# A change to a kernel

A Trainium2 kernel in Tile for eight cores. Each change is traced through the code before it is run; then its result is given, and at the end why.

## The inputs

From the reference program:

~~~python
D_MODEL = 2048
BATCH = 1
SEQ = 512
DEPTH = 1
CHUNK = 64
Q_BLOCK = 128
SB_HEAD_DIM = 64
SB_WIDTH = D_MODEL // 2
SB_HEADS = SB_WIDTH // SB_HEAD_DIM
CONV_GROUP_DIM = 64
CONV_WIDTH = D_MODEL // 4
CONV_GROUPS = CONV_WIDTH // CONV_GROUP_DIM
CONV_KERNEL = 31
SG_HEAD_DIM = 128
SG_WIDTH = D_MODEL // 4
SG_HEADS = SG_WIDTH // SG_HEAD_DIM
SG_CHUNK = 128
D_MIX = SB_WIDTH + CONV_WIDTH + SG_WIDTH
D_IN_PROJ = 3 * SB_WIDTH + 2 * CONV_WIDTH + 2 * SG_WIDTH
D_FF = ((8 * D_MODEL // 3 + 255) // 256) * 256
FFN_CONV_KERNEL = 3
EPS = 1e-6
kernel_name = 'hybrid_sb_conformer_sgmlp_block'
_first_inputs = setup_float32
_narrow_inputs = setup_float32
~~~

The reference program's inputs, by name, type and shape, before any split over the cores:

~~~text
x: bfloat16 [1, 512, 2048]
mix_norm: bfloat16 [1, 2048]
w_in: bfloat16 [1, 2048, 5120]
conv_w: bfloat16 [1, 31, 512]
conv_b: bfloat16 [1, 512]
conv_ln_g: bfloat16 [1, 512]
conv_ln_b: bfloat16 [1, 512]
sg_v_norm: bfloat16 [1, 512]
sg_w: bfloat16 [1, 4, 128, 128]
sg_b: bfloat16 [1, 4, 128]
merge_norm: bfloat16 [1, 2048]
w_out: bfloat16 [1, 2048, 2048]
ffn_norm: bfloat16 [1, 2048]
w_gate: bfloat16 [1, 2048, 5632]
w_up: bfloat16 [1, 2048, 5632]
ffn_conv_w: bfloat16 [1, 3, 5632]
ffn_conv_b: bfloat16 [1, 5632]
w_down: bfloat16 [1, 5632, 2048]
final_norm: bfloat16 [2048]
~~~

## The kernel

This version passes the check below. Parts that the changes do not touch are left out, as marked.

~~~python
from concourse import mybir
import concourse.bass as bass
from contextlib import ExitStack
BF = mybir.dt.bfloat16
F32 = mybir.dt.float32
F32R = mybir.dt.float32r
ACT = mybir.ActivationFunctionType
ALU = mybir.AluOpType
AX = mybir.AxisListType
ET = mybir.EngineType
EPS = 1e-6
KT = 16
CH = 256
# ... lines 14 to 29 left out
class Merge:
    LAT = 0.17
    def __init__(self, banks=8):
        self.free = {}
        self.events = {}
        self.chains = []
        self.banks = banks
    def add(self, prio, gen):
        self.chains.append([prio, len(self.chains), gen, 0.0, None, None])
    def _advance(self, c):
        while True:
            try:
                step = next(c[2])
            except StopIteration:
                return False
            if step[0] == "set":
                self.events[step[1]] = c[3]
            elif step[0] == "at":
                c[3] = max(c[3], step[1])
            elif step[0] == "lat":
                c[3] += step[1]
            elif step[0] == "free":
                self.banks += step[1]
            else:
# ... lines 54 to 90 stand in the diff
    nc = tc.nc
    out = outs[0]
    V, S, T, G, SY = nc.vector, nc.scalar, nc.tensor, nc.gpsimd, nc.sync
    groups = [list(range(8))]
    S.preload_act_table_set("natural_log_exp_and_others")
    pid = nc.partition_id()
    head = pid // 2
    par = pid % 2
    with tc.sbuf_pool(name="cst", bufs=1) as cp, tc.sbuf_pool(name="wts", bufs=1) as wp, \
            tc.sbuf_pool(name="act", bufs=1) as ap, tc.sbuf_pool(name="tmp", bufs=2) as tp, \
            tc.psum_pool(name="ps", bufs=8) as pp, ExitStack() as late:
        stg = ExitStack()
        sa = stg.enter_context(tc.sbuf_pool(name="sa", bufs=1))
        late.enter_context(tc.manual_schedule(engines={ET.PE, ET.Activation, ET.DVE, ET.Pool, ET.SP}))
# ... lines 105 to 157 stand in the diff
            if len(recent) >= 3:
                tc.add_manual_dep(d.ins, recent[-3].ins.name,
                                  mybir.DependencyInfo(mybir.DependencyClass.Sync, mybir.DependencyReason.DATA),
                                  reason="bound the bulk loads in flight")
# ... lines 162 to 167 stand in the diff
        wo = ins["w_out"]
        bulk(wo_b[:], wo[0, 1024:1536, :].rearrange("(p f) c -> p f c", f=4))
        bulk(wo_c[:], wo[0, 1536:2048, :].rearrange("(k p) c -> p k c", p=128))
        bulk(wo_a[:], wo[0, 0:1024, :].rearrange("(k p) c -> p k c", p=128))
# ... lines 172 to 179 stand in the diff
        G.memset(ident[:], 1.0)
        G.affine_select(out=ident[:], in_=ident[:], pattern=[[-1, 128]], compare_op=ALU.is_equal, fill=0.0, base=0, channel_multiplier=1)
        identf = cp.tile([128, 128], F32, name="identf")
        neg = cp.tile([128, 128], BF, name="neg")
        G.memset(neg[:], 0.0)
        G.affine_select(out=neg[:], in_=neg[:], pattern=[[1, 128]], compare_op=ALU.is_gt, fill=-1e38, base=0, channel_multiplier=-1)
        trif = sa.tile([128, 128], F32, name="trif")
        G.memset(trif[:], -1.0)
        G.affine_select(out=trif[:], in_=trif[:], pattern=[[-1, 128]], compare_op=ALU.is_ge, fill=0.0, base=0, channel_multiplier=1)
# ... lines 189 to 192 left out
        onesf = cp.tile([128, 128], F32, name="onesf")
# ... lines 194 to 206 left out
        G.affine_select(out=m8[:], in_=m8[:], pattern=[[-8, 16], [0, 8]], compare_op=ALU.is_ge, fill=0.0, base=0, channel_multiplier=1)
        G.affine_select(out=m8[:], in_=m8[:], pattern=[[8, 16], [0, 8]], compare_op=ALU.is_ge, fill=0.0, base=7, channel_multiplier=-1)
        epsc = cp.tile([128, 1], F32, name="epsc")
        G.memset(epsc[:], EPS)
        zeroc = cp.tile([128, 1], F32, name="zeroc")
        G.memset(zeroc[:], 0.0)
        sel8 = cp.tile([8, 128], BF, name="sel8")
# ... lines 214 to 221 stand in the diff
        sgwT = cp.tile([128, 128], BF, name="sgwT")
        fg = cp.tile([128, 256], F32, name="fg")
        hT = [sa.tile([128, KT, CH], BF, name=f"hT{c}") for c in range(2)]
        qT = [ap.tile([128, CH], BF, name=f"qT{c}") for c in range(2)]
        kT = [ap.tile([128, CH], BF, name=f"kT{c}") for c in range(2)]
        vv = [ap.tile([128, 2, 128], BF, name=f"vv{c}") for c in range(2)]
        ht = ap.tile([128, PAD + 256], BF, name="ht")
        G.memset(ht[:, 0:PAD], 0.0)
        pS = [ap.tile([128, CH], BF, name=f"pS{c}") for c in range(2)]
        pG = [ap.tile([128, 128], BF, name=f"pG{c}") for c in range(2)]
        pB = [ap.tile([64, CH], BF, name=f"pB{c}") for c in range(2)]
        dS = [ap.tile([128, 8, CH], BF, name=f"dS{c}") for c in range(2)]
        dG = [ap.tile([128, 8, 128], BF, name=f"dG{c}") for c in range(2)]
        dB = [ap.tile([128, 4, CH], BF, name=f"dB{c}") for c in range(2)]
# ... lines 236 to 238 left out
        cc = None
        sems = []
        def open_cc(n, dests):
            nonlocal cc, sems
            if cstack[0] is not None:
                cstack[0].close()
            cstack[0] = ExitStack()
            cc = cstack[0].enter_context(tc.collective(replica_groups=groups, sems=n, shared_outs=[t[:] for t in dests]))
            sems = list(cc.sems)
        def send(out_, src, **kw):
            s = sems.pop(0)
            inc = cc.remote_dma_broadcast_einops(out_, src, remote_sem=s, **kw)
            cc.wait_inc(s, inc, acquire=[out_])
# ... lines 252 to 263 stand in the diff
            yield ("D", 0.1)
            V.tensor_copy(gT[:], p[:, 0:16])
            yield ("free", 1)
            yield ("set", "gT")
            yield ("D", 0.5)
            V.tensor_copy(identf[:], ident[:])
            V.tensor_tensor(cbm[:], identf[:], bm[:], ALU.subtract)
            V.tensor_tensor(cmat[:], cbm[:, 0:64], cbm[:, 64:128], ALU.add)
            V.memset(coef[:], 0.0)
# ... lines 273 to 283 stand in the diff
            V.tensor_copy(coef[64:128, 1:32], cv_[64:128, r_cw + 30:r_cw - 1:-1])
            yield ("free", 1)
            yield ("P", 0.2, 1)
            p2 = ps("bps")
            T.matmul(p2[:, 0:1], lhsT=cbm[:], rhs=cv_[:, r_cb:r_cb + 1], start=True, stop=True)
            yield ("D", 1.1)
            V.tensor_copy(bcen[:], p2[:, 0:1])
            V.tensor_tensor(toep[:, 0:16, :], cmat[:].unsqueeze(1).to_broadcast([128, 16, 64]),
                            coef[:, 0:16].unsqueeze(2).to_broadcast([128, 16, 64]), ALU.mult)
            yield ("free", 1)
            yield ("D", 1.1)
# ... lines 295 to 301 stand in the diff
            yield ("D", 0.3)
            V.tensor_copy(sgwT[:], p3[:, 0:128])
# ... lines 304 to 358 stand in the diff
                if k4 == 0 and first:
                    p.append(ps(w))
                for k in range(k4, k4 + 4):
                    T.matmul(p[0][:, 0:n] if first else p[0][:, 128:128 + n],
                             lhsT=lhs(k), rhs=rhs(k), start=k == 0, stop=k == KT - 1)
        def proj(c, w, name):
            p = []
# ... lines 366 to 397 stand in the diff
            yield ("ev", *[f"{n}{i}" for n in "qk" for i in range(c + 1)])
            nb = 2 * c + 2
            width = [CH if i <= 2 * c else 128 for i in range(nb)]
            banks = [[0, 1]] if c == 0 else [[0, 1], [2, 3]]
            hp = slice(64 * h, 64 * h + 64)
# ... lines 403 to 468 left out
        def att_tail(c, st):
# ... lines 470 to 472 left out
            sq = tp.tile([128, CH], BF, name="asq", tag="sqb", bufs=3)
# ... lines 474 to 477 left out
            rs = tp.tile([128, CH], F32, name="ars", tag="t1", bufs=4)
            yield ("A", 0.75)
            rsqrt_(rs[:], mps[:, 0:CH], rs[:])
            yield ("D", 0.42)
            V.scalar_tensor_tensor(pS[c][:], ops[:, 0:CH], col(r_ms), rs[:], ALU.mult, ALU.mult)
# ... lines 483 to 500 stand in the diff
            yield ("free", 1)
            yield ("ev", "toep") if c == 0 else ("ev", "conv0")
            for m4 in range(4):
                yield ("P", 4 * mm(128)) if m4 else ("P", 4 * mm(128), 1)
# ... lines 505 to 510 left out
            sq = tp.tile([128, 128], BF, name="csq", tag="csq")
# ... lines 512 to 540 left out
            rsqrt_(rs2[:], m2[:, 0:128], rs2[:])
            yield ("D", 0.55)
            for o in range(2):
                V.scalar_tensor_tensor(pB[c][:, o:CH:2], yn[64 * o:64 * o + 64, :], cv_[64 * o:64 * o + 64, r_mc:r_mc + 1],
                                       rs2[64 * o:64 * o + 64, :], ALU.mult, ALU.mult)
# ... lines 546 to 575 stand in the diff
            ss = tp.tile([128, 2], F32, name="gss", tag="gss")
            S.activation(sq[:], g[:, 128:256], ACT.Square, accum_out=ss[:, 0:1])
            rsqrt_(ss[:, 1:2], ss[:, 0:1], ss[:, 0:1], 1.0 / 128)
            yield ("D", 0.26)
            vn = tp.tile([128, 128], BF, name="vn", tag="vn")
# ... lines 581 to 596 left out
            yield ("A", 0.5)
            rs = tp.tile([128, 128], F32, name="grs", tag="crs")
            rsqrt_(rs[:], m2[:, 0:128], rs[:])
            yield ("ev", "cc")
            yield ("D", 0.26)
# ... lines 602 to 608 stand in the diff
            sb = late.enter_context(tc.sbuf_pool(name="sb", bufs=1, reuse_waits="tile"))
            L = late_t
# ... lines 611 to 638 stand in the diff
                yield ("set", f"tx_{kind}{c}")
            yield ("ev", "st0", "st1")
            open_cc(4, L["dR"][:2] + L["dO"][:2])
            for kind, c in (("pt", 2), ("pt", 3), ("po", 2), ("po", 3)):
                yield ("ev", f"{kind}{c}")
# ... lines 644 to 646 left out
        def tx(kind, c):
# ... lines 648 to 655 left out
            elif kind == "pt":
                send(late_t["dR"][c][:], late_t["pt"][c][:].rearrange("p (b c) -> p b c", c=256),
                     rearrange="R (S t) b c -> S (t b) R c")
            else:
                send(late_t["dO"][c][:], po_t[c][:], repeat="R p c -> S p R c")
# ... lines 661 to 667 stand in the diff
                cs = slice(128 * m, 128 * m + 128)
                yield ("P", 10 * mm(CH), 1)
                p = ps("wop")
                pv = p[:, 0:CH]
                pw.append(p)
# ... lines 673 to 682 left out
            for m in range(2):
                cs = slice(128 * m, 128 * m + 128)
# ... lines 685 to 690 left out
            for m in range(2):
                yield ("A", 0.36)
                sq = tp.tile([128, CH], BF, name="wsq", tag="sqb", bufs=3)
# ... lines 694 to 697 left out
                V.tensor_scalar(L["pC"][c][:, 256 * m:256 * m + 256], pw[m][:, 0:CH], col(r_fn + m), None, ALU.mult)
# ... lines 699 to 704 left out
            V.tensor_copy(L["pC"][c][:, 512:514], sp[:, 0:2])
            V.tensor_tensor(L["pC"][c][:, 514:516], sp[:, 0:2], L["pC"][c][:, 512:514], ALU.subtract)
# ... lines 707 to 714 left out
            for t in range(2):
# ... lines 716 to 720 left out
                V.tensor_copy(L["x1t"][2 * c + t][:], p[:, 0:256])
                yield ("free", 1)
        def scale(c):
            L = late_t
            yield ("ev", f"tx_pC{c}")
            yield ("lat", 4.8)
# ... lines 727 to 733 stand in the diff
            for t in range(2):
                V.tensor_scalar(dg[:, 128 * t:128 * t + 128], identf[:], ss[:, t:t + 1], None, ALU.mult)
            yield ("P", 0.45, 1)
            p = ps("rsp")
            T.matmul(p[:, 0:CH], lhsT=onesf[:], rhs=dg[:], start=True, stop=True)
            yield ("D", 0.36)
            V.tensor_copy(L["rs2b"][c][:], p[:, 0:CH])
            yield ("free", 1)
# ... lines 742 to 747 stand in the diff
            yield ("lat", 4.6)
# ... lines 749 to 762 stand in the diff
                            if w is None:
                                lhs = L["wgu"][:, k, :]
                            else:
                                wt_, o = wslice(w, j)
                                lhs = wt_[:, k, o:o + 128]
                            T.matmul(gu[-1][:, 0:CH], lhsT=lhs, rhs=hk(k), start=k == 0, stop=k == KT - 1)
                fps[c, j] = gu
# ... lines 770 to 776 stand in the diff
                gu = fps[c, j]
                gpv = gu[0][0:n, 0:CH]
                upv = gu[1][:, 0:CH] if j < 5 else gu[0][64:128, 0:CH]
                rs = L["rs2b"][c]
                yield ("D", 0.5)
                gs = tp.tile([128, 2 + CH], F32, name="gs", tag="gs", bufs=3)
# ... lines 783 to 805 stand in the diff
            c = t // 2
            yield ("ev", f"act{c}")
            if t % 2:
# ... lines 809 to 820 stand in the diff
                fps["d", t, q] = p
                yield ("set", f"dq{t}{q}")
            yield ("set", f"dnp{t}")
        def down_post(t):
            L = late_t
            yield ("ev", "sb")
            pt = L["pt"][t]
# ... lines 828 to 838 left out
            V.tensor_tensor(pt[:, bass.ds(pid * 256, 256)], pt[:, bass.ds(pid * 256, 256)], L["x1t"][t][:], ALU.add)
            yield ("set", f"pt{t}")
            if t == 1:
                yield ("set", "dn1")
        def final(t):
# ... lines 844 to 853 stand in the diff
            S.activation(sq[:], p[:, 0:256], ACT.Square, accum_out=ss[:, 0:1])
# ... lines 855 to 861 stand in the diff
            yield ("D", 0.4)
            V.scalar_tensor_tensor(po[:], p[:, 0:256], ss[:, 1:2], fg[:], ALU.mult, ALU.mult)
            yield ("free", 2)
            yield ("set", f"po{t}")
            yield ("ev", f"tx_po{t}")
            yield ("lat", 3.5)
            yield ("S", 0.1)
            SY.dma_start(
                out=out[0, 128 * t:128 * t + 128, :].rearrange("(r t) (b c) -> (t b) r c", r=8, c=256),
                in_=L["dO"][t][:])
            yield ("set", f"st{t}")
# ... lines 873 to 889 stand in the diff
        mg.add(0, comm())
# ... lines 891 to 896 stand in the diff
            mg.add(16, up_post(c))
        for t in range(4):
            mg.add(25, down(t))
# ... lines 900 to 903 stand in the diff
~~~

## The check

Each version is built for the chip and then run in the instruction-level simulator with its race detector on. The run must end, and the outputs must be finite and agree with the reference within bounds. A version can fail by a data race, a semaphore race, a deadlock, NaN or inf, wrong values, a read of memory that it has not written, or a refusal by the build. The simulator fills memory that was never written with NaN and refuses most reads of bytes that still belong to an earlier tile. Tile gives a tile its slot at its first write; tiles of one tag take their slots in the order in which the code first writes them, while other ready work may be reordered; a deadlock over slots is found when the kernel is built.

## Change 1, to the kernel above

~~~diff
--- before.py
+++ after.py
@@ -54,37 +54,39 @@
                 c[4] = step
                 return True
     def run(self):
-        live = []
-        for c in self.chains:
-            if self._advance(c):
-                live.append(c)
+        live = [c for c in self.chains if self._advance(c)]
         while live:
-            best = None
-            for c in live:
+            cand = []
+            for c in list(live):
+                alive = True
+                while alive and c[4][0] == "ev" and all(e in self.events for e in c[4][1:]):
+                    c[3] = max([c[3]] + [self.events[e] for e in c[4][1:]])
+                    alive = self._advance(c)
+                if not alive:
+                    live.remove(c)
+                    continue
                 step = c[4]
                 if step[0] == "ev":
-                    if any(e not in self.events for e in step[1:]):
-                        continue
-                    t = max([c[3]] + [self.events[e] for e in step[1:]])
-                else:
-                    if len(step) > 2 and step[2] > self.banks:
-                        continue
-                    same = c[5] == "P" and step[0] == "P"
-                    t = max(c[3] if same else c[3] + self.LAT, self.free.get(step[0], 0.0))
-                key = (t, c[0], c[1])
-                if best is None or key < best[0]:
-                    best = (key, c)
-            assert best is not None, [(c[0], c[4]) for c in live]
-            c = best[1]
+                    continue
+                if len(step) > 2 and step[2] > self.banks - (c[0] >= 10) * (step[2] > 0):
+                    continue
+                same = c[5] == "P" and step[0] == "P"
+                t = max(c[3] if same else c[3] + self.LAT, self.free.get(step[0], 0.0))
+                cand.append((t, c[0], c[1], c))
+            if not live:
+                break
+            assert cand, [(c[0], c[4]) for c in live]
+            best = min(cand, key=lambda e: e[:3])
+            limit = best[0] + 0.6 * best[3][4][1]
+            best = min((e for e in cand if e[3][4][0] == best[3][4][0] and e[0] <= limit),
+                       key=lambda e: (e[1], e[0], e[2]))
+            t, c = best[0], best[3]
             step = c[4]
-            if step[0] == "ev":
-                c[3] = best[0][0]
-            else:
-                c[3] = best[0][0] + step[1]
-                self.free[step[0]] = c[3]
-                c[5] = step[0]
-                if len(step) > 2:
-                    self.banks -= step[2]
+            c[3] = t + step[1]
+            self.free[step[0]] = c[3]
+            c[5] = step[0]
+            if len(step) > 2:
+                self.banks -= step[2]
             if not self._advance(c):
                 live.remove(c)
 def kernel(tc, ins, outs):
@@ -105,53 +107,56 @@
         def ps(name, dt=F32, n=512):
             return pp.tile([128, n], dt, name=name, tag="ps")
         x_in, w_in = ins["x"], ins["w_in"]
-        xrow = [sa.tile([128, 2048], BF, name=f"xrow{t}") for t in range(4)]
+        xr = [sa.tile([128, 2048], BF, name=f"xrow{t}") for t in range(2)]
+        xrow = xr * 2
         stg0 = sa.tile([16, 128], BF, name="stg0")
-        stage = sa.tile([128, 128], BF, name="stage")
-        r_fn, r_ms, r_mg = 0, 2, 3
-        r_fw, r_fb, r_cw = 4, 22, 28
-        r_cb, r_lg, r_lb, r_mc = 59, 60, 61, 62
-        NR = 63
-        G.memset(stage[0:64, :], 0.0)
-        SY.dma_start(out=stg0[:], in_=ins["mix_norm"][0].rearrange("(k p) -> k p", p=128))
-        for t in range(2):
-            SY.dma_start(out=xrow[t][:], in_=x_in[0, 128 * t:128 * t + 128, :])
-        def load_w(name, *cols):
-            w = sa.tile([128, KT, 128], BF, name=name)
-            o = 0
-            for c, n in cols:
-                SY.dma_start(out=w[:, :, o:o + n], in_=w_in[0, :, bass.ds(c, n)].rearrange("(k p) c -> p k c", p=128))
-                o += n
-            return w
-        w_cv = load_w("w_cv", (pid * 64 + 3072, 64), (pid * 64 + 3584, 64))
-        SY.dma_start(out=stage[r_cw:r_cw + 31, 0:64], in_=ins["conv_w"][0])
-        for r, n in ((r_cb, "conv_b"), (r_lg, "conv_ln_g"), (r_lb, "conv_ln_b")):
-            SY.dma_start(out=stage[r:r + 1, 0:64], in_=ins[n][0:1, :])
-        SY.dma_start(out=stage[r_mc:r_mc + 1, 0:64], in_=ins["merge_norm"][0:1, bass.ds(pid * 64 + 1024, 64)])
-        SY.dma_start(out=stage[r_ms:r_ms + 1, :], in_=ins["merge_norm"][0:1, bass.ds(pid * 128, 128)])
-        SY.dma_start(out=stage[r_mg:r_mg + 1, :], in_=ins["merge_norm"][0:1, bass.ds(head * 128 + 1536, 128)])
+        stg1 = sa.tile([36, 64], BF, name="stg1")
+        stg2 = sa.tile([4, 128], BF, name="stg2")
+        stg3 = sa.tile([24, 128], BF, name="stg3")
         gv = cp.tile([128, 128], BF, name="gv")
         sgb = cp.tile([128, 128], BF, name="sgb")
         sgw = sa.tile([128, 128], BF, name="sgw")
         fg8 = sa.tile([8, 256], BF, name="fg8")
-        w_u = load_w("w_u", (head * 128 + 4096, 128))
-        SY.dma_start(out=gv[:], in_=ins["sg_v_norm"][0:1, bass.ds(head * 128, 128)].to_broadcast([128, 128]))
-        SY.dma_start(out=sgb[:], in_=ins["sg_b"][0, bass.ds(head, 1), :].to_broadcast([128, 128]))
-        SY.dma_start(out=sgw[:], in_=ins["sg_w"][0, bass.ds(head, 1), :, :].rearrange("o i j -> (o i) j"))
-        w_v = load_w("w_v", (head * 128 + 4608, 128))
-        SY.dma_start(out=stage[r_fn:r_fn + 2, :], in_=ins["ffn_norm"][0].rearrange("(k p) -> k p", p=128))
+        r_cw, r_cb, r_lg, r_lb, r_mc, NR = 1, 0, 32, 33, 34, 35
+        r_fn, r_ms, r_mg = 0, 2, 3
+        G.memset(stg3[:], 0.0)
+        def ld(out_, in_):
+            SY.dma_start(out=out_, in_=in_)
+        def ld_x(t):
+            ld(xrow[t][:], x_in[0, 128 * t:128 * t + 128, :])
+        def new_w(name):
+            return sa.tile([128, KT, 128], BF, name=name)
+        def ld_w(w, o, c, n):
+            ld(w[:, :, o:o + n], w_in[0, :, bass.ds(c, n)].rearrange("(k p) c -> p k c", p=128))
+        w_cv, w_q, w_k, w_u, w_v, w_vv = (new_w(f"w{i}") for i in range(6))
+        fcw, fcb = ins["ffn_conv_w"], ins["ffn_conv_b"]
+        ld_x(0)
+        ld(stg0[:], ins["mix_norm"][0].rearrange("(k p) -> k p", p=128))
+        ld(stg1[r_cw:r_cw + 31, :], ins["conv_w"][0])
+        ld_x(1)
+        ld(stg1[r_cb:r_cb + 1, :], ins["conv_b"][0:1, :])
+        ld(stg1[r_lg:r_lg + 1, :], ins["conv_ln_g"][0:1, :])
+        ld_w(w_cv, 0, pid * 64 + 3072, 64)
+        ld(stg1[r_lb:r_lb + 1, :], ins["conv_ln_b"][0:1, :])
+        ld_w(w_cv, 64, pid * 64 + 3584, 64)
+        ld(stg1[r_mc:r_mc + 1, :], ins["merge_norm"][0:1, bass.ds(pid * 64 + 1024, 64)])
+        ld_w(w_q, 0, pid * 128, 128)
+        ld(stg2[r_ms:r_ms + 1, :], ins["merge_norm"][0:1, bass.ds(pid * 128, 128)])
+        ld(stg2[r_mg:r_mg + 1, :], ins["merge_norm"][0:1, bass.ds(head * 128 + 1536, 128)])
+        ld_w(w_k, 0, pid * 128 + 1024, 128)
+        ld(stg2[r_fn:r_fn + 2, :], ins["ffn_norm"][0].rearrange("(k p) -> k p", p=128))
+        ld(sgw[:], ins["sg_w"][0, bass.ds(head, 1), :, :].rearrange("o i j -> (o i) j"))
+        ld_w(w_u, 0, head * 128 + 4096, 128)
+        ld(gv[:], ins["sg_v_norm"][0:1, bass.ds(head * 128, 128)].to_broadcast([128, 128]))
+        ld(sgb[:], ins["sg_b"][0, bass.ds(head, 1), :].to_broadcast([128, 128]))
+        ld_w(w_v, 0, head * 128 + 4608, 128)
+        ld_x(2)
+        ld_w(w_vv, 0, pid * 128 + 2048, 128)
         for k in range(3):
-            SY.dma_start(out=stage[r_fw + 6 * k:r_fw + 6 * k + 5, :],
-                         in_=ins["ffn_conv_w"][0, k, 0:640].rearrange("(j p) -> j p", p=128))
-        SY.dma_start(out=stage[r_fw + 5:r_fw + 18:6, 0:64], in_=ins["ffn_conv_w"][0, :, 640:704])
-        SY.dma_start(out=stage[r_fb:r_fb + 5, :], in_=ins["ffn_conv_b"][0, 0:640].rearrange("(j p) -> j p", p=128))
-        SY.dma_start(out=stage[r_fb + 5:r_fb + 6, 0:64], in_=ins["ffn_conv_b"][0:1, 640:704])
-        SY.dma_start(out=fg8[:], in_=ins["final_norm"].rearrange("(b c) -> b c", c=256))
-        w_q = load_w("w_q", (pid * 128, 128))
-        w_k = load_w("w_k", (pid * 128 + 1024, 128))
-        w_vv = load_w("w_vv", (pid * 128 + 2048, 128))
-        for t in range(2, 4):
-            SY.dma_start(out=xrow[t][:], in_=x_in[0, 128 * t:128 * t + 128, :])
+            ld(stg3[5 * k:5 * k + 5, :], fcw[0, k, 0:640].rearrange("(j p) -> j p", p=128))
+        ld_x(3)
+        ld(stg3[15:18, 0:64], fcw[0, :, 640:704])
+        ld(stg3[18:23, :], fcb[0, 0:640].rearrange("(j p) -> j p", p=128))
         recent = []
         def bulk(out_, in_):
             d = SY.dma_start(out=out_, in_=in_)
@@ -162,6 +167,8 @@
             recent.append(d)
         xo = ap.tile([128, 4, 256], BF, name="xo")
         bulk(xo[:], x_in[0, :, bass.ds(pid * 256, 256)].rearrange("(t p) c -> p t c", p=128))
+        ld(stg3[23:24, 0:64], fcb[0:1, 640:704])
+        ld(fg8[:], ins["final_norm"].rearrange("(b c) -> b c", c=256))
         wo_a = wp.tile([128, 8, 256], BF, name="wo_a")
         wo_b = wp.tile([128, 4, 256], BF, name="wo_b")
         wo_c = wp.tile([128, 4, 256], BF, name="wo_c")
@@ -172,8 +179,8 @@
         wg = [wp.tile([128, KT, n], BF, name=f"wg{i}") for i, n in enumerate((384, 320))]
         wu = [wp.tile([128, KT, n], BF, name=f"wu{i}") for i, n in enumerate((384, 320))]
         for i, (c0, n) in enumerate(((0, 384), (384, 320))):
-            for q in range(4):
-                for w, nm in ((wg, "w_gate"), (wu, "w_up")):
+            for w, nm in ((wg, "w_gate"), (wu, "w_up")):
+                for q in range(4):
                     bulk(w[i][:, 4 * q:4 * q + 4, :],
                          ins[nm][0, 512 * q:512 * q + 512, c0:c0 + n].rearrange("(k p) c -> p k c", p=128))
         ident = cp.tile([128, 128], BF, name="ident")
@@ -214,8 +221,12 @@
         G.memset(sel8[:], 1.0)
         G.affine_select(out=sel8[:], in_=sel8[:], pattern=[[0, 16], [1, 8]], compare_op=ALU.is_equal, fill=0.0, base=0, channel_multiplier=-1)
         gT = cp.tile([128, 16], F32, name="gT")
-        cc_ = cp.tile([128, 64], F32, name="cc_")
-        cv_ = cp.tile([128, 64], F32, name="cv_")
+        cc_ = cp.tile([128, 28], F32, name="cc_")
+        rsc = [cp.tile([128, 2], F32, name=f"rsc{c}") for c in range(2)]
+        rsel = [cp.tile([128, 1], F32, name=f"rsel{c}") for c in range(2)]
+        rsb = [ap.tile([128, CH], F32, name=f"rsb{c}") for c in range(2)]
+        dC0 = ap.tile([128, 8, 516], BF, name="dC0")
+        cv_ = cp.tile([128, 36], F32, name="cv_")
         coef = cp.tile([128, 32], F32, name="coef")
         toep = cp.tile([128, 32, 64], BF, name="toep")
         bcen = cp.tile([128, 1], F32, name="bcen")
@@ -252,12 +263,14 @@
         def rsqrt_(out_, in_, tmp, scale=1.0):
             S.activation(tmp, in_, ACT.Ln, bias=epsc[0:in_.shape[0]], scale=scale)
             S.activation(out_, tmp, ACT.Exp, scale=-0.5)
+        def mf(n):
+            return n / 1950.0
         def mm(n):
             return n / 2400.0
         def col(r):
             return cc_[:, r:r + 1]
         def prep():
-            yield ("at", 2.5)
+            yield ("at", 3.9)
             yield ("P", 0.1, 1)
             p = ps("gps", BF, 1024)
             T.transpose(p[:, 0:16], stg0[:], ident[0:16, 0:16])
@@ -273,11 +286,11 @@
             yield ("D", 0.3)
             V.tensor_copy(tri[:], trif[:])
             V.tensor_copy(negone[:], negonef[:])
-            yield ("at", 11.0)
+            yield ("at", 10.2)
             yield ("P", 0.2, 1)
             p = ps("vps", BF, 1024)
-            T.transpose(p[0:64, 0:NR], stage[0:NR, 0:64], ident[0:NR, 0:NR])
-            T.transpose(p[64:128, 0:NR], stage[0:NR, 0:64], ident[0:NR, 0:NR])
+            T.transpose(p[0:64, 0:NR], stg1[0:NR, :], ident[0:NR, 0:NR])
+            T.transpose(p[64:128, 0:NR], stg1[0:NR, :], ident[0:NR, 0:NR])
             yield ("D", 0.5)
             V.tensor_copy(cv_[:, 0:NR], p[:, 0:NR])
             V.tensor_copy(coef[0:64, 0:31], cv_[0:64, r_cw + 30:r_cw - 1:-1])
@@ -295,7 +308,7 @@
             V.tensor_tensor(toep[:, 16:32, :], cmat[:].unsqueeze(1).to_broadcast([128, 16, 64]),
                             coef[:, 16:32].unsqueeze(2).to_broadcast([128, 16, 64]), ALU.mult)
             yield ("set", "toep")
-            yield ("at", 15.0)
+            yield ("at", 17.0)
             yield ("P", 0.2, 1)
             p3 = ps("wps", BF, 1024)
             T.transpose(p3[:, 0:128], sgw[:], ident[:])
@@ -304,55 +317,87 @@
             V.memset(sgwT[64:128, 0:64], 0.0)
             yield ("free", 1)
             yield ("set", "sgwT")
-            yield ("at", 19.0)
-            yield ("P", 0.3, 2)
+            yield ("P", 0.2, 1)
             p4 = ps("cps", BF, 1024)
-            T.transpose(p4[:, 0:NR], stage[0:NR, :], ident[0:NR, 0:NR])
-            p5 = ps("fps")
+            T.transpose(p4[:, 0:4], stg2[:], ident[0:4, 0:4])
+            yield ("D", 0.1)
+            V.tensor_copy(cc_[:, 0:4], p4[:, 0:4])
+            yield ("free", 1)
+            yield ("set", "cc")
+            yield ("at", 30.0)
+            yield ("P", 0.2, 1)
+            p4 = ps("cps", BF, 1024)
+            T.transpose(p4[:, 0:24], stg3[:], ident[0:24, 0:24])
+            yield ("P", 0.2, 1)
+            p5 = ps("fgps")
             T.matmul(p5[:, 0:256], lhsT=sel8[:], rhs=fg8[:], start=True, stop=True)
             yield ("D", 0.1)
-            V.tensor_copy(cc_[:, 0:NR], p4[:, 0:NR])
-            yield ("set", "cc")
+            V.tensor_copy(cc_[:, 4:28], p4[:, 0:24])
+            yield ("free", 1)
+            yield ("set", "cf")
             yield ("D", 0.35)
             V.tensor_copy(fg[:], p5[:, 0:256])
-            yield ("free", 2)
+            yield ("free", 1)
+            yield ("set", "fg")
         def rows(t, at):
+            c = t // 2
             yield ("at", at)
-            yield ("A", 1.9)
+            yield ("G", 2.4)
             sq = sa.tile([128, 2048], BF, name="sq", tag="sq")
-            ss = tp.tile([128, 2], F32, name="ss", tag="ss")
-            S.activation(sq[:], xrow[t][:], ACT.Square, accum_out=ss[:, 0:1])
+            G.scalar_tensor_tensor(sq[:], xrow[t][:], 1.0, xrow[t][:], ALU.mult, ALU.mult, accum_out=rsc[c][:, t % 2:t % 2 + 1])
+            yield ("set", f"sq{t}")
+        def rsum(c):
+            yield ("ev", f"sq{2 * c}", f"sq{2 * c + 1}")
             yield ("A", 0.4)
-            rsqrt_(ss[:, 1:2], ss[:, 0:1], ss[:, 0:1], 1.0 / 2048)
-            yield ("D", 0.6)
-            V.tensor_scalar(xrow[t][:], xrow[t][:], ss[:, 1:2], None, ALU.mult)
-            yield ("set", f"row{t}")
-        def xpose(c):
-            yield ("ev", f"row{2 * c}", f"row{2 * c + 1}", "gT")
+            rsqrt_(rsc[c][:], rsc[c][:], rsc[c][:], 1.0 / 2048)
+            yield ("set", f"rsc{c}")
+            yield ("D", 0.4)
+            dg = tp.tile([128, CH], F32, name="dg", tag="t1", bufs=4)
+            for t in range(2):
+                V.tensor_scalar(dg[:, 128 * t:128 * t + 128], identf[:], rsc[c][:, t:t + 1], None, ALU.mult)
+            V.tensor_copy(rsel[c][:], rsc[c][:, bass.ds(par, 1)])
+            yield ("P", 0.45, 1)
+            p = ps("rsp")
+            T.matmul(p[:, 0:CH], lhsT=onesf[:], rhs=dg[:], start=True, stop=True)
+            yield ("D", 0.36)
+            V.tensor_copy(rsb[c][:], p[:, 0:CH])
+            yield ("free", 1)
+            yield ("set", f"rsb{c}")
+        def xpose(t, at):
+            c, cs = t // 2, slice(128 * (t % 2), 128 * (t % 2) + 128)
+            yield ("at", at)
+            yield ("ev", "gT")
             ks = []
-            for k4 in range(4):
-                yield ("P", 8 * mm(128), 1)
+            for b in range(2):
+                yield ("P", 8 * mm(128) * (2 if c == 0 else 1), 1)
                 p = ps("xps", BF, 1024)
-                for kk in range(4):
-                    for t in range(2):
-                        T.transpose(p[:, kk * 256 + t * 128:kk * 256 + t * 128 + 128],
-                                    xrow[2 * c + t][:, (4 * k4 + kk) * 128:(4 * k4 + kk) * 128 + 128], ident[:])
+                for kk in range(8):
+                    T.transpose(p[:, kk * 128:kk * 128 + 128], xrow[t][:, (8 * b + kk) * 128:(8 * b + kk) * 128 + 128], ident[:])
+                yield ("set", f"xp{t}{b}")
                 ks.append(p)
-            for k4 in range(4):
-                p = ks[k4]
-                if k4 % 2 == 0:
-                    yield ("D", 1.15)
-                    V.tensor_tensor(hT[c][:, 4 * k4:4 * k4 + 4, :], p[:].rearrange("p (k t) -> p k t", k=4),
-                                    gT[:, 4 * k4:4 * k4 + 4].unsqueeze(2).to_broadcast([128, 4, CH]), ALU.mult)
-                else:
-                    yield ("lat", -1.15)
-                    yield ("A", 1.3)
-                    for kk in range(4):
-                        S.activation(hT[c][:, 4 * k4 + kk, :], p[:, kk * 256:kk * 256 + 256],
-                                     ACT.Copy, scale=gT[:, 4 * k4 + kk:4 * k4 + kk + 1])
-                yield ("free", 1)
-            yield ("lat", 0.3)
-            yield ("set", f"hT{c}")
+                for o, n in ((0, 8),) if b == 0 else ((0, 4),):
+                    yield ("D", 0.06 + 0.14 * n)
+                    V.tensor_tensor(hT[c][:, 8 * b + o:8 * b + o + n, cs], p[:, 128 * o:128 * (o + n)].rearrange("p (k t) -> p k t", k=n),
+                                    gT[:, 8 * b + o:8 * b + o + n].unsqueeze(2).to_broadcast([128, n, 128]), ALU.mult)
+                if b == 0:
+                    yield ("free", 1)
+                    yield ("lat", -1.3)
+            yield ("lat", -0.6)
+            yield ("A", 1.04)
+            for kk in range(4, 8):
+                S.activation(hT[c][:, 8 + kk, cs], ks[1][:, kk * 128:kk * 128 + 128],
+                             ACT.Copy, scale=gT[:, 8 + kk:9 + kk])
+            yield ("free", 1)
+            yield ("lat", 0.2)
+            yield ("set", f"hT{t}")
+        def xsel(c):
+            yield ("ev", f"hT{2 * c}", f"hT{2 * c + 1}")
+            yield ("G", 2.5)
+            xs = sa.tile([128, KT, 128], BF, name="xs", tag="xs")
+            xs_t[c] = xs
+            G.tensor_copy(xs[:], hT[c][:, :, bass.ds(par * 128, 128)])
+            yield ("set", f"xs{c}")
+        xs_t = {}
         def acc(p, w, lhs, rhs, n, first=True):
             for k4 in range(0, KT, 4):
                 yield ("P", 4 * mm(n)) if k4 else ("P", 4 * mm(n), 1 if first else 0)
@@ -366,32 +411,35 @@
             yield from acc(p, name, lambda k: w[:, k, :], lambda k: hT[c][:, k, :], CH)
             return p[0]
         def qkv(c, at):
-            yield ("ev", f"hT{c}")
+            yield ("ev", f"hT{2 * c}", f"hT{2 * c + 1}")
             yield ("at", at)
             p = yield from proj(c, w_q, "qps")
             yield ("set", f"pq{c}")
-            yield ("A", 0.36)
-            S.activation(qT[c][:], p[:, 0:CH], ACT.Copy, scale=0.125)
+            yield ("ev", f"rsb{c}")
+            yield ("D", 0.42)
+            V.scalar_tensor_tensor(qT[c][:], p[:, 0:CH], 0.125, rsb[c][:], ALU.mult, ALU.mult)
             yield ("free", 1)
             yield ("set", f"q{c}")
         def kproj(c, at):
-            yield ("ev", f"hT{c}")
+            yield ("ev", f"hT{2 * c}", f"hT{2 * c + 1}")
             yield ("at", at)
             p = yield from proj(c, w_k, "kps")
             yield ("set", f"pk{c}")
+            yield ("ev", f"rsb{c}")
             yield ("D", 0.36)
-            V.tensor_copy(kT[c][:], p[:, 0:CH])
+            V.tensor_tensor(kT[c][:], p[:, 0:CH], rsb[c][:], ALU.mult)
             yield ("free", 1)
             yield ("set", f"k{c}")
         def vproj(c, at):
-            yield ("ev", f"hT{c}")
+            yield ("ev", f"hT{2 * c}", f"hT{2 * c + 1}")
             yield ("at", at)
             p = []
             yield from acc(p, "vvps", lambda k: hT[c][:, k, 0:128], lambda k: w_vv[:, k, :], 128)
             yield from acc(p, "", lambda k: hT[c][:, k, 128:256], lambda k: w_vv[:, k, :], 128, False)
             yield ("set", f"pv{c}")
-            yield ("D", 0.36)
-            V.tensor_copy(vv[c][:], p[0][:, 0:256].rearrange("p (t c) -> p t c", t=2))
+            yield ("A", 0.52)
+            for t in range(2):
+                S.activation(vv[c][:, t, :], p[0][:, 128 * t:128 * t + 128], ACT.Copy, scale=rsc[c][:, t:t + 1])
             yield ("free", 1)
             yield ("set", f"v{c}")
         def att_head(c, h, st):
@@ -483,18 +531,21 @@
             yield ("free", 2)
             yield ("set", f"pS{c}")
         def conv(c, at):
-            yield ("ev", f"hT{c}")
+            yield ("ev", f"hT{2 * c}", f"hT{2 * c + 1}")
             yield ("at", at)
             p = yield from proj(c, w_cv, "cps")
             yield ("set", f"pc{c}")
-            yield ("D", 0.36)
+            yield ("ev", f"rsb{c}")
+            yield ("D", 0.56)
             e = tp.tile([64, CH], F32, name="ce", tag="t1", bufs=4)
-            V.tensor_scalar(e[:], p[64:128, 0:CH], -40.0, None, ALU.max)
+            V.tensor_tensor(e[:], p[64:128, 0:CH], rsb[c][64:128, :], ALU.mult)
+            V.tensor_scalar(e[:], e[:], -40.0, None, ALU.max)
             yield ("A", 1.0)
             S.activation(e[:], e[:], ACT.Exp, scale=-1.0)
             S.activation(e[:], e[:], ACT.Ln, bias=1.0)
             S.activation(e[:], e[:], ACT.Exp, scale=-1.0)
-            yield ("D", 0.4)
+            yield ("D", 0.6)
+            V.tensor_tensor(e[:], e[:], rsb[c][0:64, :], ALU.mult)
             for o in range(2):
                 V.tensor_tensor(ht[64 * o:64 * o + 64, PAD + 128 * c:PAD + 128 * c + 128],
                                 p[0:64, o:CH:2], e[:, o::2], ALU.mult)
@@ -546,30 +597,30 @@
             yield ("free", 1)
             yield ("set", f"conv{c}")
         def sgu(c, at):
-            yield ("ev", f"hT{c}")
+            yield ("ev", f"hT{2 * c}", f"hT{2 * c + 1}")
             yield ("at", at)
-            yield ("D", 0.6)
-            xs = sa.tile([128, KT, 128], BF, name="xs", tag="xs")
-            V.tensor_copy(xs[:], hT[c][:, :, bass.ds(par * 128, 128)])
+            yield ("ev", f"xs{c}")
+            xs = xs_t[c]
             p = []
             yield from acc(p, "ups", lambda k: w_u[:, k, :], lambda k: xs[:, k, :], 128)
             yield from acc(p, "", lambda k: xs[:, k, :], lambda k: w_v[:, k, :], 128, False)
             p = p[0]
             yield ("set", f"pu{c}")
+            yield ("ev", f"rsc{c}")
             g = tp.tile([128, CH], F32, name="gg", tag="gg")
             e = tp.tile([128, CH], F32, name="ge", tag="t1", bufs=4)
             yield ("A", 0.36)
-            S.activation(g[:], p[:, 0:CH], ACT.Square)
+            S.activation(g[:], p[:, 0:CH], ACT.Square, scale=rsel[c][:, 0:1])
             yield ("D", 1.0)
             V.tensor_scalar(g[:], g[:], 0.044715, 1.0, ALU.mult, ALU.add)
-            V.tensor_tensor(g[:], g[:], p[:, 0:CH], ALU.mult)
+            V.scalar_tensor_tensor(g[:], p[:, 0:CH], rsel[c][:, 0:1], g[:], ALU.mult, ALU.mult)
             V.tensor_scalar(g[:], g[:], -25.0, None, ALU.max)
             yield ("A", 1.0)
             S.activation(e[:], g[:], ACT.Exp, scale=-1.5957691216057308)
             S.activation(e[:], e[:], ACT.Ln, bias=1.0)
             S.activation(e[:], e[:], ACT.Exp, scale=-1.0)
             yield ("D", 0.34)
-            V.tensor_tensor(g[:], e[:], p[:, 0:CH], ALU.mult)
+            V.scalar_tensor_tensor(g[:], p[:, 0:CH], rsel[c][:, 0:1], e[:], ALU.mult, ALU.mult)
             yield ("free", 1)
             yield ("A", 0.7)
             sq = tp.tile([128, 128], BF, name="gsq", tag="gsq")
@@ -602,7 +653,9 @@
             V.scalar_tensor_tensor(pG[c][:], y[:], col(r_mg), rs[:], ALU.mult, ALU.mult)
             yield ("free", 1)
             yield ("set", f"sg{c}")
-        late_t = {}
+        late_t = {"dC": [dC0], "pC": [ap.tile([128, 516], BF, name=f"pC{c}") for c in range(2)],
+                  "x1t": [ap.tile([128, 256], F32, name=f"x1t{t}") for t in range(4)],
+                  "rs2b": rsb}
         def switch():
             yield ("ev", "pq1", "pk1", "pv1", "pc1", "pu1")
             stg.close()
@@ -611,28 +664,28 @@
             L["act"] = [sb.tile([128, 6, CH], BF, name=f"act{c}") for c in range(2)]
             L["dR"] = [sb.tile([128, 8, 256], BF, name=f"dR{t}") for t in range(2)] * 2
             L["dO"] = [sb.tile([128, 8, 256], BF, name=f"dO{t}") for t in range(2)] * 2
-            L["dC"] = [sb.tile([128, 8, 516], BF, name=f"dC{c}") for c in range(2)]
-            L["pC"] = [sb.tile([128, 516], BF, name=f"pC{c}") for c in range(2)]
-            L["x1t"] = [sb.tile([128, 256], F32, name=f"x1t{t}") for t in range(4)]
-            L["rs2b"] = [sb.tile([128, CH], F32, name=f"rs2b{c}") for c in range(2)]
+            L["dC"].append(sb.tile([128, 8, 516], BF, name="dC1"))
             L["wgu"] = sb.tile([128, KT, 128], BF, name="wgu")
             L["pt"] = [sb.tile([128, 2048], BF, name=f"pt{t}") for t in range(2)] * 2
             L["wd"] = [sb.tile([128, 2048], BF, name=f"wd{j}") for j in range(6)]
+            G.memset(L["wd"][5][64:128, :], 0.0)
+            for c in range(2):
+                G.memset(L["act"][c][64:128, 5, :], 0.0)
             for j in range(6):
                 n = 128 if j < 5 else 64
                 bulk(L["wd"][j][0:n, :], ins["w_down"][0, 128 * j:128 * j + n, :])
             yield ("set", "sb")
         def comm():
             L = late_t
-            open_cc(4, dB[:1] + dG[:1] + dS[:1] + dB[1:])
-            for kind, c in (("conv", 0), ("sg", 0), ("pS", 0), ("conv", 1)):
+            open_cc(7, dB + dG + dS + [dC0])
+            for kind, c in (("conv", 0), ("sg", 0), ("pS", 0), ("pC", 0), ("conv", 1), ("sg", 1), ("pS", 1)):
                 yield ("ev", f"{kind}{c}")
                 yield ("G", 0.1)
                 tx(kind, c)
                 yield ("set", f"tx_{kind}{c}")
             yield ("ev", "sb")
-            open_cc(8, dG[1:] + dS[1:] + L["dC"] + L["dR"][:2] + L["dO"][:2])
-            for kind, c in (("sg", 1), ("pC", 0), ("pS", 1), ("pC", 1), ("pt", 0), ("pt", 1), ("po", 0), ("po", 1)):
+            open_cc(5, L["dC"][1:] + L["dR"][:2] + L["dO"][:2])
+            for kind, c in (("pC", 1), ("pt", 0), ("pt", 1), ("po", 0), ("po", 1)):
                 yield ("ev", f"{kind}{c}")
                 yield ("G", 0.1)
                 tx(kind, c)
@@ -661,7 +714,7 @@
         x1f_t, po_t, fps = {}, {}, {}
         def wout(c):
             L = late_t
-            yield ("ev", f"tx_conv{c}", f"tx_sg{c}", "sb")
+            yield ("ev", f"tx_conv{c}", f"tx_sg{c}")
             yield ("lat", 3.0)
             pw = []
             for m in range(2):
@@ -727,7 +780,7 @@
             ss = tp.tile([128, 2], F32, name="fss", tag="fss")
             yield ("D", 0.15)
             V.tensor_reduce(ss[:], L["dC"][c][:, :, 512:516].rearrange("p r (l t) -> p t r l", l=2), AX.XY, ALU.add)
-            yield ("A", 0.4 if c == 0 else 3.0)
+            yield ("A", 0.4)
             rsqrt_(ss[:], ss[:], ss[:], 1.0 / 2048)
             yield ("D", 0.3)
             dg = tp.tile([128, CH], F32, name="dg", tag="t1", bufs=4)
@@ -742,6 +795,13 @@
             yield ("set", f"rs2b{c}")
         def wslice(w, j):
             return w[j // 3], 128 * (j % 3)
+        def wgu():
+            yield ("ev", "sb")
+            yield ("at", 58.0)
+            for o, w in ((0, wg), (64, wu)):
+                yield ("D", 0.6)
+                V.tensor_copy(late_t["wgu"][:, :, o:o + 64], w[1][:, :, 256:320])
+            yield ("set", "wgu")
         def up_pe(c):
             L = late_t
             yield ("ev", f"tx_pC{c}")
@@ -749,14 +809,12 @@
             def hk(k):
                 return L["dC"][c][:, k // 2, 256 * (k % 2):256 * (k % 2) + 256]
             for j in range(6):
-                if j == 5 and c == 0:
-                    yield ("D", 1.2)
-                    V.tensor_copy(L["wgu"][:, :, 0:64], wg[1][:, :, 256:320])
-                    V.tensor_copy(L["wgu"][:, :, 64:128], wu[1][:, :, 256:320])
+                if j == 5:
+                    yield ("ev", "wgu")
                 gu = []
                 for w in ((wg, wu) if j < 5 else (None,)):
                     for k4 in range(0, KT, 4):
-                        yield ("P", 4 * mm(CH)) if k4 else ("P", 4 * mm(CH), 1)
+                        yield ("P", 4 * mf(CH)) if k4 else ("P", 4 * mf(CH), 1)
                         if k4 == 0:
                             gu.append(ps("fps"))
                         for k in range(k4, k4 + 4):
@@ -770,7 +828,7 @@
                 yield ("set", f"up{c}{j}")
         def up_post(c):
             L = late_t
-            yield ("ev", f"rs2b{c}")
+            yield ("ev", f"rs2b{c}", "cf", "sb")
             for j in range(6):
                 n = 128 if j < 5 else 64
                 yield ("ev", f"up{c}{j}")
@@ -783,23 +841,32 @@
                 V.tensor_copy(gs[0:n, 0:2], halo[c][0:n, j, :])
                 V.tensor_tensor(gs[0:n, 2:2 + CH], gpv, rs[0:n, :], ALU.mult)
                 yield ("A", 0.31)
+                fw = [5 * k + j if j < 5 else 15 + k for k in range(3)]
+                fw = [cc_[0:n, 4 + r:5 + r] for r in fw]
                 cv = tp.tile([128, CH], F32, name="cv", tag="cv", bufs=2)
                 S.activation(cv[0:n, :], gs[0:n, 2:2 + CH], ACT.Identity,
-                             bias=cc_[0:n, r_fb + j:r_fb + j + 1], scale=cc_[0:n, r_fw + 12 + j:r_fw + 13 + j])
+                             bias=cc_[0:n, 22 + j:23 + j], scale=fw[2])
                 yield ("lat", -0.45)
                 yield ("D", 0.4)
                 V.tensor_copy(halo[c + 1][0:n, j, :], gs[0:n, CH:CH + 2])
                 u = tp.tile([128, CH], F32, name="fu", tag="fu", bufs=2)
                 V.tensor_tensor(u[0:n, :], upv, rs[64 if n == 64 else 0:128, :], ALU.mult)
                 yield ("free", len(gu))
-                yield ("D", 0.7)
+                yield ("D", 0.9)
                 for k in (1, 0):
-                    V.scalar_tensor_tensor(cv[0:n, :], gs[0:n, k:k + CH],
-                                           cc_[0:n, r_fw + 6 * k + j:r_fw + 6 * k + j + 1], cv[0:n, :], ALU.mult, ALU.add)
-                yield ("A", 0.31)
-                S.activation(cv[0:n, :], cv[0:n, :], ACT.Silu)
-                yield ("D", 0.34)
-                V.tensor_tensor(L["act"][c][0:n, j, :], cv[0:n, :], u[0:n, :], ALU.mult)
+                    V.scalar_tensor_tensor(cv[0:n, :], gs[0:n, k:k + CH], fw[k], cv[0:n, :], ALU.mult, ALU.add)
+                e = gs[0:n, 0:CH]
+                V.tensor_scalar(e, cv[0:n, :], -40.0, None, ALU.max)
+                yield ("A", 1.0)
+                S.activation(e, e, ACT.Exp, scale=-1.0)
+                S.activation(e, e, ACT.Ln, bias=1.0)
+                S.activation(e, e, ACT.Exp, scale=-1.0)
+                yield ("lat", -1.0)
+                yield ("D", 0.3)
+                V.tensor_tensor(u[0:n, :], u[0:n, :], cv[0:n, :], ALU.mult)
+                yield ("lat", 0.6)
+                yield ("D", 0.3)
+                V.tensor_tensor(L["act"][c][0:n, j, :], u[0:n, :], e, ALU.mult)
             yield ("set", f"act{c}")
         def down(t):
             L = late_t
@@ -809,12 +876,12 @@
                 yield ("ev", f"dnp{t - 1}")
             dp = {}
             for q in range(4):
-                yield ("P", 3 * mm(512), 1)
+                yield ("P", 3 * mf(512), 1)
                 p = ps("dps")
                 for j in range(6):
-                    n = 128 if j < 5 else 64
+                    n = 128
                     if j == 3:
-                        yield ("P", 3 * mm(512))
+                        yield ("P", 3 * mf(512))
                     T.matmul(p[:], lhsT=L["act"][c][0:n, j, 128 * (t % 2):128 * (t % 2) + 128],
                              rhs=L["wd"][j][0:n, 512 * q:512 * q + 512], start=j == 0, stop=j == 5)
                 dp[q] = p
@@ -844,10 +911,11 @@
             L = late_t
             yield ("ev", f"tx_pt{t}")
             yield ("lat", 3.5)
-            yield ("P", 8 * mm(256), 1)
+            yield ("P", 8 * mf(256), 1)
             p = ps("rps")
             for r in range(8):
                 T.matmul(p[:, 0:256], lhsT=ident[:], rhs=L["dR"][t][:, r, :], start=r == 0, stop=r == 7)
+            yield ("ev", "fg")
             sq = tp.tile([128, 256], BF, name="osq", tag="sqb", bufs=3)
             ss = tp.tile([128, 2], F32, name="oss", tag="oss")
             yield ("A", 0.5)
@@ -855,7 +923,7 @@
             yield ("P", 0.1, 1)
             p2 = ps("rp2")
             T.matmul(p2[:, 0:1], lhsT=m8[:], rhs=ss[:, 0:1], start=True, stop=True)
-            yield ("A", 0.4 if t == 3 else 3.0)
+            yield ("A", 0.4)
             rsqrt_(ss[:, 1:2], p2[:, 0:1], ss[:, 1:2], 1.0 / 2048)
             po = tp.tile([128, 256], BF, name="po", tag="po")
             po_t[t] = po
@@ -873,17 +941,18 @@
         mg = Merge()
         mg.add(0, prep())
         for t in range(4):
-            mg.add(1 + t // 2, rows(t, (4.5, 6.0, 26.0, 27.5)[t]))
-        mg.add(1, xpose(0))
-        mg.add(2, xpose(1))
+            mg.add(3 + t // 2, rows(t, (4.0, 5.6, 22.4, 26.8)[t]))
+            mg.add(2 + t // 2, xpose(t, (4.4, 6.0, 22.8, 27.2)[t]))
         for c in range(2):
+            mg.add(2, rsum(c))
+            mg.add(2, xsel(c))
             st = {}
             pr = 3 + 10 * c
-            mg.add(pr + 3, conv(c, 9.5))
-            mg.add(pr + 2, sgu(c, 15.5))
-            mg.add(pr + 1, qkv(c, 18.5))
-            mg.add(pr + 1, kproj(c, 21.5))
-            mg.add(pr + 1, vproj(c, 24.5))
+            mg.add(pr + 1, conv(c, 9.4))
+            mg.add(pr + 1, qkv(c, 12.3))
+            mg.add(pr + 1, kproj(c, 15.2))
+            mg.add(pr + 2, sgu(c, 21.0))
+            mg.add(pr + 1, vproj(c, 25.5))
             for h in range(2):
                 mg.add(pr, att_head(c, h, st))
             mg.add(pr, att_tail(c, st))
@@ -891,6 +960,7 @@
         mg.add(0, switch())
         mg.add(2, wout(0))
         mg.add(18, wout(1))
+        mg.add(20, wgu())
         for c in range(2):
             mg.add(15, scale(c))
             mg.add(30, up_pe(c))
@@ -900,4 +970,5 @@
             mg.add(14, down_post(t))
             mg.add(13, final(t))
         mg.run()
+        print("MODEL", {k: round(v + 8.25, 1) for k, v in mg.events.items()})
         cstack[0].close()
~~~

### Trace

1. Hunks in order.
 - `Merge.run`: "ev" steps advance at once; chains of priority 10 and above keep one bank in reserve; choice by priority within a time window.
 - Loads: four `xrow` tiles become two (`xrow = xr * 2`); `stage` splits into `stg1`, `stg2`, `stg3`; all loads are reordered.
 - Bulk: q and w loops swapped; late `stg3` and `fg8` loads.
 - `cc_` is 28 wide, `cv_` 36; `rsc`, `rsel`, `rsb`, `dC0` are new.
 - `prep`: the transposes follow the new staging.
 - `rows` squares on GpSimd; `rsum`, `xsel` and per-tile `xpose` are new.
 - Projections take the row scale after the matmul, through `rsb`, `rsc`, `rsel`.
 - `late_t`, `switch`, `comm`: buffers move out of `sb`; collectives of 7 and 5 semaphores replace 4 and 8.
 - `wgu` chain, `up_post` without Silu, `down` contracting 128 rows for j=5, new order of chains.

2. `stg1`: `r_cb` = 0, `r_cw` = 1 with 31 rows (1..31), then 32, 33, 34. NR = 35, so the transpose reads rows 0..34, all loaded. The slice `r_cw + 30:r_cw - 1:-1` is 31:0:-1, which gives columns 31 down to 1: 31 elements, matching `coef[0:64, 0:31]`. Closed.

3. `stg2`: rows 0,1 `ffn_norm`, 2 and 3 `merge_norm`; four rows, all written. `stg3`: memset to zero, then 0..14, 15..17, 18..22 and 23. In `cc_` these sit at 4 + r. `fw` gives 4+5k+j, or 4+15+k for j=5; the bias 22+j is 4+18+j. All agree with the loads. Closed.

4. `xrow`. The names are `xr = [... for t in range(2)]` and `xrow = xr * 2`. So xrow[0] and xrow[2] are one tile object, and xrow[1] and xrow[3] another; there is no second `tile()` call and no rotation of slots. Does each load come after the readers of the previous rows?

5. The calls are traced in Python order. `ld_x(0)`, `ld_x(1)`, `ld_x(2)` and `ld_x(3)` are all called in the straight part of `kernel`, each issuing `SY.dma_start(out=xrow[t][:], ...)`. The readers are in generators: `G.scalar_tensor_tensor(sq[:], xrow[t][:], ...)` in `rows` and `T.transpose(..., xrow[t][...], ident[:])` in `xpose`. A generator body runs only when `_advance` calls `next`, which happens in `mg.run()` at the end of `kernel`.

6. By hand: the tile behind xrow[0] is written with x rows 0..127 by `ld_x(0)`, then with rows 256..383 by `ld_x(2)`. Only afterwards are `rows(0)` and `xpose(0)` recorded. The tile behind xrow[1] gets rows 128..255, then 384..511. Tile derives dependencies from the access history in that order: `ld_x(2)` is a write after `ld_x(0)`'s write, and `rows(0)` is a read after `ld_x(2)`'s write. No recorded reader stands between the two writes, so nothing asks `ld_x(2)` to wait for a reader of rows 0..127.

7. Could the times save it? `yield ("at", 4.0)` for t=0 against 22.4 for t=2 only moves the model clock that chooses emission order inside `run`; it issues no wait and cannot place a read ahead of a call already traced. So `rows(0)` waits for the last load of its tile and reads rows 256..383. In the previous version four distinct tiles made the order of loads harmless.

8. Consequence: `hT[0]` is filled by `xpose(0)` and `xpose(1)` from rows 256..511, and `hT[1]` from the same rows. `qT[0]`, `kT[0]`, `vv[0]`, the conv input and the `sgu` of chunk 0 all belong to the wrong tokens; attention and conv of chunk 1 use that wrong history. `xo`, the residual, is loaded apart and stays right. Everything is finite, and the accesses are ordered through Tile, so neither a race nor NaN follows from this.

9. Operands. `rows` uses SBUF only on GpSimd, as does `xsel`, so the bar on GpSimd in PSUM (the Trainium skill's page PSUM — Partial Sum Buffer) is kept. Whether that engine's `scalar_tensor_tensor` takes `accum_out`, the Trainium skill does not say; this remains a small doubt. In `conv`, p[64:128] with `rsb[c][64:128]` has only one PSUM input.

10. `rsel` is written in the D step after `rsc{c}` is set, while `sgu` waits only on `rsc{c}`. Can the read be traced first? `sgu(0)` starts at 21.0 and must do its matmuls, and `rsum(0)` follows squares begun at 4.0 and 5.6. For c=1, `sgu` waits for `xs1`, a GpSimd copy of 2.5 after both hT tiles. The write comes earlier in the planned order.

11. `xs` has one slot. `xsel(1)` needs hT2 and hT3, with `at` 27.2 for the latter; `sgu(0)` is due at 21.0, so its matmuls are traced earlier. Closed on the planned times.

12. Tail. `down` reads 128 rows of `wd[5]` and `act`: `G.memset(L["wd"][5][64:128, :], 0.0)` and the `act` memset fill rows 64..127, and `up_post` waits on "sb". `rs2b` is now `rsb`: `scale(c)` follows `tx_pC{c}`, past every reader of `rsb[c]`. In `up_post`, `e = gs[0:n, 0:CH]` is overwritten only after both taps and the halo copy have read `gs`. The first collective has 7 destinations (2+2+2+1) and 7 sends; the second 5 (1+2+2) and 5 sends.

13. Space: `dC0`, `pC`, `x1t` and `rsb` move from `sb` to lasting pools, 16.4 KB each way, so the late sum hardly changes. The `sb` part is now 67,648 bytes (6144 + 8192 + 8192 + 8256 + 4096 + 8192 + 24576), above the `sa` part, whose weights, hT, xs, xrow and sq make about 57 KB. No growth of the peak shows.

14. Weighing: the overwritten `xrow` tiles are certain on every schedule, since the order of tracing fixes them. The GpSimd operand form is a lesser doubt that would stop the build earlier. The forecast is finite output that differs from the reference, most plainly in the first 256 tokens.

Verdict before the run: it gives wrong values (chance of passing: 4 in 100).

### Result

The version was refused by the build.

~~~text
ValueError: I-289: Engine Pool is invalid for TensorScalarPtr instruction. Must be DVE. A scalar_tensor_tensor runs only on the Vector engine (DVE), and the compiler refuses the program. Use nc.vector.scalar_tensor_tensor
~~~

## Trying a fix

I-289 says that a `scalar_tensor_tensor` (TensorScalarPtr) was placed on Pool and must be on DVE. The line is `G.scalar_tensor_tensor(sq[:], xrow[t][:], 1.0, ...)` in `rows`, which change 1 put in place of a ScalarE Square. It is the only printed use of that form on `G`. Step 9 doubted its `accum_out`; the form itself is what is refused. A repair needs the row sums without that form on `G`: `G.tensor_tensor` keeps the squares on GpSimd and `V.tensor_reduce` adds them. Behind it lies the fault of steps 4 to 8: `ld_x(2)` and `ld_x(3)` overwrite shared tiles before any reader is traced. Moving both loads behind `sq` and `xp` events keeps two tiles and the space they save. `switch` must also wait for the last staging readers, `sq3` and `cf`.

~~~diff
--- before.py
+++ after.py
@@ -151,9 +151,7 @@
         ld(sgb[:], ins["sg_b"][0, bass.ds(head, 1), :].to_broadcast([128, 128]))
         ld_w(w_v, 0, head * 128 + 4608, 128)
-        ld_x(2)
         ld_w(w_vv, 0, pid * 128 + 2048, 128)
         for k in range(3):
             ld(stg3[5 * k:5 * k + 5, :], fcw[0, k, 0:640].rearrange("(j p) -> j p", p=128))
-        ld_x(3)
         ld(stg3[15:18, 0:64], fcw[0, :, 640:704])
         ld(stg3[18:23, :], fcb[0, 0:640].rearrange("(j p) -> j p", p=128))
@@ -340,10 +338,18 @@
             yield ("free", 1)
             yield ("set", "fg")
+        def late_x(t):
+            yield ("ev", f"sq{t - 2}", f"xp{t - 2}1")
+            S.dma_start(out=xrow[t][:], in_=x_in[0, 128 * t:128 * t + 128, :])
+            yield ("set", f"xl{t}")
         def rows(t, at):
             c = t // 2
+            if t > 1:
+                yield ("ev", f"xl{t}")
             yield ("at", at)
             yield ("G", 2.4)
             sq = sa.tile([128, 2048], BF, name="sq", tag="sq")
-            G.scalar_tensor_tensor(sq[:], xrow[t][:], 1.0, xrow[t][:], ALU.mult, ALU.mult, accum_out=rsc[c][:, t % 2:t % 2 + 1])
+            G.tensor_tensor(sq[:], xrow[t][:], xrow[t][:], ALU.mult)
+            yield ("D", 2.2)
+            V.tensor_reduce(rsc[c][:, t % 2:t % 2 + 1], sq[:], AX.X, ALU.add)
             yield ("set", f"sq{t}")
         def rsum(c):
@@ -368,4 +374,6 @@
             yield ("at", at)
             yield ("ev", "gT")
+            if t > 1:
+                yield ("ev", f"xl{t}")
             ks = []
             for b in range(2):
@@ -658,5 +666,5 @@
                   "rs2b": rsb}
         def switch():
-            yield ("ev", "pq1", "pk1", "pv1", "pc1", "pu1")
+            yield ("ev", "pq1", "pk1", "pv1", "pc1", "pu1", "sq3", "cf")
             stg.close()
             sb = late.enter_context(tc.sbuf_pool(name="sb", bufs=1, reuse_waits="tile"))
@@ -942,4 +950,6 @@
         mg.add(0, prep())
         for t in range(4):
+            if t > 1:
+                mg.add(0, late_x(t))
             mg.add(3 + t // 2, rows(t, (4.0, 5.6, 22.4, 26.8)[t]))
             mg.add(2 + t // 2, xpose(t, (4.4, 6.0, 22.8, 27.2)[t]))
~~~

Pool now gets a plain elementwise multiply, and the sum runs on the Vector engine, so I-289 should go. Each late load of x is traced after both readers of the old rows and before those of the new ones. The refusal came early in `mg.run()`, so later lines were never tried: a stall over banks in `Merge`, a space total, or an ordering fault in the new collectives may still show. These outweigh the small doubt over the reduction's form. Chance of passing: 62 in 100.

The patched version passed the check.

The pass confirms that the Pool form was the refused one and that the patch cures it for the check; the patched version was not run on a chip. Squares stay on GpSimd, but DVE gains four reductions, and the later loads of x now wait for readers. Four `xrow` tiles were another cure for the overwrite, at the cost of space. Correction: "`switch` must also wait" is unproven, as is the refusal coming "early in `mg.run()`"; no run tested either alone.

## Why change 1 failed

The rule comes from the build's message: `scalar_tensor_tensor` exists only on the Vector engine, so engine and opcode decide the refusal, whatever the data or order. Before the change, `S.activation(sq[:], xrow[t][:], ACT.Square, accum_out=ss[:, 0:1])` placed the square and its sum on ScalarE, and no Pool instruction of this form was needed.

On a chip. The build refuses this version, so no program exists and nothing reaches a chip.

The trace in hindsight. Step 9 went wrong. It met the right line, but asked only "Whether that engine's `scalar_tensor_tensor` takes `accum_out`", left that as "a small doubt", and assumed that the instruction itself exists on GpSimd. The printed code offered a hint: its other visible `scalar_tensor_tensor` calls all use `V`, and this change alone writes one on `G`, in place of an `S.activation`. Step 14 then ranked a build refusal, which precedes any run, below a value fault.

The second fault, of steps 4 to 8, follows from the printed tracing order: `ld_x(2)` and `ld_x(3)` overwrite shared tiles before their readers are traced. The wrong values themselves were never seen in a run, because the build stopped first. The patched version moves both loads behind those readers in the same patch, so its pass does not test this fault alone. The sums in step 13 recount correctly: 67,648 and 57,344 bytes.

To carry over. When a change moves work from one engine to another, check first that the opcode is legal on the new engine, before its operands and accumulator output. Rank a doubt about that above value faults, because the build decides it before any run.
